# A change to a kernel

A Trainium2 kernel in Tile for eight cores. Each change is traced through the code before it is run; then its result is given, and at the end why.

## The inputs

From the reference program:

~~~python
D_MODEL = 1024
BATCH = 1
SEQ = 256
DEPTH = 2
D_FF = 2816
NORM_EPS = 1e-6
FFN_RES_WEIGHT = 0.5
GM_WIDTH = 512
GM_GROUPS = 4
GM_CHUNK = 128
RET_HEADS = 4
RET_DK = 64
RET_DV = 128
RET_CHUNK = 128
NSA_HEADS = 8
NSA_KV = 2
NSA_REP = NSA_HEADS // NSA_KV
NSA_DH = 64
CMP_LEN = 32
CMP_STRIDE = 16
CMP_HIDDEN = 128
SLC_BLOCK = 64
N_SELECT = 16
WINDOW = 512
Q_BLOCK = 128
N_NSA_BRANCH = 3
N_MIXERS = 3
MIX_WIDTH = 512
IN_SPLITS = (GM_WIDTH, GM_WIDTH, RET_HEADS * RET_DK, RET_HEADS * RET_DK, RET_HEADS * RET_DV, RET_HEADS * RET_DV, NSA_HEADS * NSA_DH, 6 * NSA_KV * NSA_DH, N_NSA_BRANCH * NSA_HEADS)
D_IN = sum(IN_SPLITS)
BIG = 1e9
NEG = -1e30
kernel_name = 'hybrid_gmlp_retention_nsa_macaron'
_first_inputs = setup_float32
_narrow_inputs = setup_float32
~~~

The reference program's inputs, by name, type and shape, before any split over the cores:

~~~text
x: bfloat16 [1, 256, 1024]
ffn1_norm: bfloat16 [2, 1024]
ffn1_w1: bfloat16 [2, 1024, 5632]
ffn1_w2: bfloat16 [2, 2816, 1024]
mix_norm: bfloat16 [2, 1024]
w_in: bfloat16 [2, 1024, 3864]
gm_ln_g: bfloat16 [2, 512]
gm_ln_b: bfloat16 [2, 512]
gm_ws: bfloat16 [2, 4, 128, 128]
gm_bs: bfloat16 [2, 4, 128]
ret_gn_g: bfloat16 [2, 512]
ret_gn_b: bfloat16 [2, 512]
cmp_pos: bfloat16 [2, 2, 32, 64]
cmp_w1: bfloat16 [2, 2, 2048, 128]
cmp_w2: bfloat16 [2, 2, 128, 64]
w_branch_out: bfloat16 [2, 3, 512, 1024]
w_merge_gate: bfloat16 [2, 1024, 3072]
b_merge_gate: bfloat16 [2, 3072]
w_o: bfloat16 [2, 1024, 1024]
ffn2_norm: bfloat16 [2, 1024]
ffn2_w1: bfloat16 [2, 1024, 5632]
ffn2_w2: bfloat16 [2, 2816, 1024]
final_norm: bfloat16 [1024]
~~~

## The kernel

This version passes the check below. Parts that the changes do not touch are left out, as marked.

~~~python
from concourse import bass, mybir
A = mybir.AluOpType
F = mybir.ActivationFunctionType
X = mybir.AxisListType.X
BF = mybir.dt.bfloat16
F32 = mybir.dt.float32
ALL = ("core_a", "core_b", "hbm")
EPS = 1e-6
FC = 352
MJ = (118, 117, 117)
DEPTH = 5
EARLY = 1000
EAGER = 2000
WINDOW = 120
LEAD = 2500.0
SOON = 2000.0
WIN = 835
def input_shard_spec():
    return {
        "ffn1_w2": (None, ALL, None),
        "ffn2_w2": (None, ALL, None),
        "w_branch_out": (None, None, None, ALL),
        "w_o": (None, ALL, None),
        "gm_ln_g": (None, ALL),
        "gm_ln_b": (None, ALL),
        "ret_gn_g": (None, ALL),
        "ret_gn_b": (None, ALL),
    }
def kernel(tc, ins, outs):
    nc = tc.nc
    Kernel(tc, nc, ins, outs[0]).run()
TABLE = {F.Tanh: "exp", F.Exp: "exp"}
CUBE = 0.044715
ROOT = 0.7978845608028654
DATA, WAR, AFTER, TURN = 1, 2, 3, 4
LATENCY = {
    "PE": dict(PE=0, DVE=197, ACT=197, POOL=200, SP=200),
    "DVE": dict(PE=160, DVE=127, ACT=128, POOL=90, SP=150),
    "ACT": dict(PE=190, DVE=142, ACT=142, POOL=110, SP=150),
    "POOL": dict(PE=137, DVE=75, ACT=100, POOL=98, SP=150),
    "SP": dict(PE=0, DVE=0, ACT=0, POOL=0, SP=0),
}
def latency(kind, a, b):
    if kind == DATA:
        return LATENCY[a][b]
    return 0 if a == b else 100 if kind == TURN else 60
BANKS = {"A": 4, "B": 2, "C": 2}
def region(ap):
    size = mybir.dt.size(ap.dtype)
    dims = ap.ap
    if not isinstance(ap.offset, int):
        return ap.tensor.name, 0, 128, 0, 1 << 30
    ps, np_ = dims[0]
    p0, f0 = divmod(ap.offset, ps)
    if ap.tensor.name.startswith("win"):
        f0 %= WIN
        dims = dims[-1:] * 2
    hi = f0 + sum(s * (n - 1) for s, n in dims[1:]) + 1
    return ap.tensor.name, p0, p0 + np_, f0 * size, hi * size
def load_ns(in_):
    size = mybir.dt.size(in_.dtype)
    run, n = 1, 1
    for s, k in reversed(in_.ap):
        n *= k
        if s == run:
            run *= k
    return max(60, n * size / 337.0 * (2 if run * size < 512 else 1))
def overlap(a, b):
    return a[1] < b[2] and b[1] < a[2] and a[3] < b[4] and b[3] < a[4]
def cols(ap):
    n = 1
    for _, k in ap.ap[1:]:
        n *= k
    return n
class Op:
    __slots__ = ("eng", "cost", "lat", "calls", "reads", "writes", "preds", "succs", "table", "dma", "tail", "npred", "ready", "idx", "tiles", "end", "lead", "alts", "after", "pick", "go", "out", "fill")
    def __init__(self, eng, cost, lat, call, reads, writes):
        self.eng, self.cost, self.lat, self.calls = eng, cost, lat, [call]
        self.reads, self.writes = list(reads), list(writes)
        self.preds, self.succs = {}, []
        self.table = None
        self.dma = 0
        self.lead = 0.0
        self.after = ()
        self.out = None
        self.fill = 0
        self.alts = None
class Engine:
    def __init__(self, rec, name, real):
        self.rec, self.name, self.real = rec, name, real
    def __getattr__(self, method):
        def call(*args, **kw):
            self.rec.add(self.name, method, getattr(self.real, method), args, kw)
        return call
class Recorder:
    def __init__(self, nc):
        self.ops, self.avail, self.rotation = [], {}, {}
        self.real = nc
        self.tensor = Engine(self, "PE", nc.tensor)
        self.vector = Engine(self, "DVE", nc.vector)
        self.scalar = Engine(self, "ACT", nc.scalar)
        self.gpsimd = Engine(self, "POOL", nc.gpsimd)
        self.sync = Engine(self, "SP", nc.sync)
        self.fresh = True
        self.lead = 0.0
    def either(self, *fns):
        k = len(self.ops)
        for f in fns:
            f()
        ops = self.ops[k:]
        del self.ops[k + 1:]
        ops[0].alts = ops
    def cut(self):
        self.fresh = True
    def add(self, eng, method, fn, args, kw):
        args = list(args)
        isap = lambda a: hasattr(a, "tensor") and hasattr(a, "ap")
        out = kw["out"] if "out" in kw else args[0]
        ins = [a for a in (args if "out" in kw else args[1:]) if isap(a)]
        ins += [a for k, a in kw.items() if isap(a) and k not in ("out", "accum_out")]
        outs = [out] + ([kw["accum_out"]] if kw.get("accum_out") is not None else [])
        n = cols(out)
        lat, table, tin = 60, None, max([cols(a) for a in ins] + [n])
        if eng == "PE":
            cost, lat = max(13 + n * 0.5, 35), 170
            if method == "matmul" and ins[0].dtype == F32:
                cost *= 4
        elif method == "dma_start":
            cost, lat = 60, 2500
        elif eng == "DVE":
            ps = [str(a.tensor.name).startswith("ps") for a in ins]
            two = sum(cols(a) > 1 for a in ins) > 1 or method in ("bn_stats", "tensor_reduce")
            bf = all(a.dtype == BF for a in ins if cols(a) > 1)
            scal = sum(cols(a) == 1 for a in ins) if tin > 1 else 0
            rate = 0.55 if bf and (two or any(ps)) else 0.27 if bf else 1.06 if two or any(ps) else 0.55
            cost = 64 + 61 * scal + tin * rate
        elif eng == "ACT":
            per = sum(isap(kw.get(k)) for k in ("scale", "bias"))
            src = str(ins[0].tensor.name).startswith("ps")
            cost = (51 if src else 93) + 0.84 * tin + 93 * (per + len(outs) - 1)
            if method == "activation":
                table = TABLE.get(args[2])
        else:
            cost = 505 + 160 * (n - 1) if A.pow in args else 80 + tin * (3.8 if method == "tensor_scalar" else 2.5 if method == "tensor_tensor" else 1.1)
        call = lambda: fn(*args, **kw)
        reads, writes = [region(a) for a in ins], [region(a) for a in outs]
        if eng == "PE" and not self.fresh and self.ops and self.ops[-1].eng == "PE":
            last = self.ops[-1]
            if not kw.get("start", True) and last.writes[-1][0] == writes[0][0]:
                last.calls.append(call)
                last.cost += cost
                last.reads += reads
                last.writes += writes
                return
        self.fresh = False
        op = Op(eng, cost, lat, call, reads, writes)
        op.table = table
        op.lead = self.lead
        op.out = out if method == "matmul" and kw.get("start") and region(out)[1] == 0 and out.dtype == F32 and cols(out) > 8 else None
        self.ops.append(op)
    def send(self, call, dst, src, ns):
        op = Op("POOL", 80, 0, call, [region(src)], [region(dst)])
        op.dma = ns
        op.lead = self.lead
        self.ops.append(op)
    def tile(self, name, tag, bufs):
        self.rotation.setdefault(tag, []).append((name, bufs))
    def link(self, psum_tag):
        seen = {}
        touch = {}
        for i, op in enumerate(self.ops):
            op.idx = i
            op.ready = 0.0
            op.preds, op.succs = {}, []
            op.tiles = {r[0] for r in op.reads + op.writes}
            def dep(j, kind):
                if j != i:
                    op.preds[j] = min(op.preds.get(j, TURN), kind)
            for r in op.reads:
                bank = r[0] in psum_tag
                for q, j, w in seen.get(r[0], ()):
                    if w and (bank or overlap(q, r)):
                        dep(j, DATA)
                    elif bank and self.ops[j].eng != op.eng:
                        dep(j, TURN)
                for q, t in self.avail.get(r[0], ()):
                    if overlap(q, r):
                        op.ready = max(op.ready, t)
            for r in op.writes:
                bank = r[0] in psum_tag
                for q, j, w in seen.get(r[0], ()):
                    if overlap(q, r):
                        dep(j, DATA if w else WAR)
                    elif bank and self.ops[j].eng != op.eng:
                        dep(j, TURN)
            for o in op.after:
                dep(o.idx, AFTER)
            for r in op.reads:
                seen.setdefault(r[0], []).append((r, i, False))
            for r in op.writes:
                seen.setdefault(r[0], []).append((r, i, True))
            for t in op.tiles:
                touch.setdefault(t, []).append(i)
        for tag, tiles in self.rotation.items():
            for k in range(len(tiles)):
                name, bufs = tiles[k]
                if k >= bufs and name in touch:
                    old = touch.get(tiles[k - bufs][0], ())
                    for i in touch[name]:
                        for j in old:
                            if j < i:
                                self.ops[i].preds.setdefault(j, WAR)
        for op in self.ops:
            for j, kind in op.preds.items():
                self.ops[j].succs.append((op.idx, kind))
        for op in reversed(self.ops):
            extra = op.dma + 800 if op.dma else 0
            op.tail = op.cost + extra + max([latency(kind, op.eng, self.ops[k].eng) + self.ops[k].tail for k, kind in op.succs], default=0)
            op.npred = len(op.preds)
        for op in self.ops:
            op.tail += op.lead
        return touch
    def schedule(self, psum_tag):
        touch = self.link(psum_tag)
        left = {t: len(v) for t, v in touch.items()}
        held, opened = {}, {}
        banks = {t: [0.0] * n for t, n in BANKS.items()}
        free = {}
        table = None
        dma_free = 0.0
        ready = [op for op in self.ops if op.npred == 0]
        order = []
        while ready:
            best = None
            cand = []
            for op in ready:
                base = op.ready
                for t in op.tiles:
                    if t in psum_tag and t not in held:
                        bank = banks[psum_tag[t]]
                        base = max(base, min(bank)) if bank else 1e18
                pick = None
                for alt in op.alts or (op,):
                    s = max(free.get(alt.eng, 0.0), base)
                    if alt.table is not None and alt.table != table:
                        s = max(s, free.get("ACT", 0.0) + 1283)
                    if pick is None or s + alt.cost < pick[0] + pick[2].cost:
                        pick = (s, op, alt)
                cand.append(pick)
            first = min(c[0] for c in cand)
            assert first < 1e17, "no bank"
            near = [c for c in cand if c[0] <= first + WINDOW]
            lead = min(near, key=lambda c: (c[0], c[1].idx))[2].eng
            s, op, alt = max((c for c in near if c[2].eng == lead), key=lambda c: (c[1].tail, -c[1].idx))
            ready.remove(op)
            op.pick = alt
            order.append(op)
            for t in op.tiles:
                if t in psum_tag and t not in held:
                    b = banks[psum_tag[t]]
                    opened[t] = min(b)
                    b.remove(min(b))
                    held[t] = 0.0
            op.fill = 0
            if alt.eng == "PE" and op.out is not None:
                at = free.get("PE", 0.0)
                for t in op.tiles:
                    if t in held and held[t] == 0.0:
                        at = max(at, opened[t])
                op.fill = max(0, min(60, int((s - at - 250) / 75)))
            end = s + alt.cost
            free[alt.eng] = end
            if alt.table is not None:
                table = alt.table
            done = end
            if op.dma:
                op.go = max(end + 330, dma_free)
                dma_free = op.go + op.dma
                done = dma_free + (450 if op.dma > 300 else 330)
            op.end = end
            for t in op.tiles:
                left[t] -= 1
                if t in held:
                    held[t] = max(held[t], end + 60)
                    if left[t] == 0:
                        banks[psum_tag[t]].append(held[t])
            for k, kind in op.succs:
                nxt = self.ops[k]
                wait = done if op.dma and kind == DATA else end + latency(kind, alt.eng, nxt.eng)
                nxt.ready = max(nxt.ready, wait)
                nxt.npred -= 1
                if nxt.npred == 0:
                    ready.append(nxt)
        assert len(order) == len(self.ops)
        self.span = max(op.end for op in order)
        self.touch = touch
        return order
    def place(self, loads, start, before):
        busy = sorted((op.go, op.go + op.dma) for op in self.ops if op.dma > 100)
        t, times = start, []
        for o, i, r, ns in loads:
            old = self.touch.get(before.get(r[0]), ())
            t = max([t] + [self.ops[j].end + 1500 for j in old])
            for a, b in busy:
                if t < b and t + ns > a + 150:
                    t = b
            times.append(t)
            t += ns + 20
        return times
class Kernel:
    def __init__(self, tc, nc, ins, out):
        self.tc, self.nc, self.ins, self.out = tc, nc, ins, out
        self.uid = 0
        self.psum_tag = {}
        self.arrivals = []
        self.clock = 1600.0
    def name(self, s):
        self.uid += 1
        return f"{s}_{self.uid}"
    def run(self):
        from contextlib import ExitStack
        tc = self.tc
        with ExitStack() as es:
            self.cst = es.enter_context(tc.sbuf_pool(name="cst", bufs=1))
            self.wp = es.enter_context(tc.sbuf_pool(name="wp", bufs=1))
            self.xp = es.enter_context(tc.sbuf_pool(name="xp", bufs=1))
            self.wk = es.enter_context(tc.sbuf_pool(name="wk", bufs=2))
            self.ps = es.enter_context(tc.psum_pool(name="ps", bufs=1))
            self.body()
    def psum(self, shape, dt=F32, tag="A", bufs=4):
        t = self.ps.tile([128, 512], F32, tag=tag, bufs=bufs, name=self.name("ps" + tag))
        self.psum_tag[t[:].tensor.name] = tag
        n = 1
        for d in shape[1:]:
            n *= d
        if dt == BF:
            ap = t[:].bitcast(BF)[0:shape[0], 0:n]
        else:
            ap = t[0:shape[0], 0:n]
        return ap if len(shape) == 2 else ap.rearrange("p (a b) -> p a b", a=shape[1])
    def work(self, shape, dt, tag, bufs=2):
        t = self.wk.tile(shape, dt, tag=tag, bufs=bufs, name=self.name(tag))
        self.nc.tile(t[:].tensor.name, tag, bufs)
        return t
    def body(self):
        tc, nc, ins = self.tc, self.nc, self.ins
        cst, xp = self.cst, self.xp
        self.sp = nc.sync.partition_id()
        self.vp = nc.vector.partition_id()
        self.xr = [xp.tile([128, 1024], BF, name=f"xr{c}") for c in range(2)]
        nc.scalar.dma_start(out=self.xr[0][:], in_=ins["x"][0, 0:128, :])
        self.rows1 = cst.tile([24, 128], BF, name="rows1")
        nc.scalar.dma_start(out=self.rows1[0:8, :], in_=ins["ffn1_norm"][0, :].rearrange("(b P) -> b P", b=8))
        nc.scalar.dma_start(out=self.xr[1][:], in_=ins["x"][0, 128:256, :])
        nc.scalar.dma_start(out=self.rows1[8:24, :], in_=ins["mix_norm"].rearrange("l (b P) -> (l b) P", b=8))
        self.loads()
        R2 = range(2)
        self.ra = [[[xp.tile([128, 512], BF, name=f"ra{i}{c}{q}") for q in R2] for c in R2] for i in range(6)]
        self.ssb = [[xp.tile([128, 1], F32, name=f"ssb{i}{c}") for c in R2] for i in range(6)]
        self.xb = [[xp.tile([128, 1024], BF, name=f"xb{i}{c}") for c in R2] for i in range(6)]
        self.stb = [[xp.tile([128, 8, 6], F32, name=f"stb{l}{c}") for c in R2] for l in R2]
        self.hbb = [[xp.tile([128, 8, 8], BF, name=f"hbb{l}{c}") for c in R2] for l in R2]
        self.yb = [[[xp.tile([128, 4, 128], BF, name=f"yb{l}{n}{c}") for c in R2] for n in range(3)] for l in R2]
        def flat(t):
            return [u for s in t for u in flat(s)] if isinstance(t, list) else [t]
        shared = [t[:] for t in flat([self.ra, self.ssb, self.xb, self.stb, self.hbb, self.yb])]
        nsem = 2 * (4 * 6 + 2 * (1 + 1 + 3))
        with tc.collective(replica_groups=[list(range(8))], shared_outs=shared, sems=nsem) as cc:
            self.cc = cc
            self.isem = 0
            ET = mybir.EngineType
            rec = self.nc = Recorder(nc)
            self.compute()
            loads = [(o, i, region(o), load_ns(i)) for o, i in self.later]
            start = self.clock
            times = [start + 1000.0 * k for k in range(len(loads))]
            best = None
            for _ in range(12):
                rec.avail = self.avail()
                for (o, i, r, ns), t in zip(loads, times):
                    rec.avail.setdefault(r[0], []).append((r, t + ns + 1000))
                order = rec.schedule(self.psum_tag)
                times = rec.place(loads, start, self.before)
                if best is None or rec.span < best[0]:
                    best = (rec.span, order, times, [(op, op.pick, op.end, op.fill) for op in order])
            self.issue(loads, *best[1:])
    def issue(self, loads, order, times, picks):
        tc, nc = self.tc, self.nc.real
        ET = mybir.EngineType
        queue = [(t - (EAGER if k < self.nfirst else EARLY), o, i) for k, ((o, i, r, ns), t) in enumerate(zip(loads, times))]
        gates = []
        wait = mybir.DependencyInfo(mybir.DependencyClass.Sync, mybir.DependencyReason.DATA)
        with tc.manual_schedule(engines={ET.PE, ET.DVE, ET.Activation, ET.Pool, ET.SP}):
            for op, alt, end, fill in picks:
                while queue and queue[0][0] < end - alt.cost:
                    t, o, i = queue.pop(0)
                    one = nc.sync.dma_start(out=o, in_=i)
                    done = [g for g in gates if g[0] <= t]
                    if done:
                        tc.add_manual_dep(one.ins, max(done, key=lambda g: g[0])[1], wait, reason="turn")
                for _ in range(fill):
                    d = op.out if op.out.ndim == 2 else op.out[:, 0, :]
                    d = d[:, 0:min(128, cols(d))]
                    nc.tensor.matmul(d, self.ident[:, 0:d.shape[0]], self.ident[:, 0:cols(d)], start=True, stop=True)
                for call in alt.calls:
                    got = call()
                if alt.eng in ("PE", "DVE", "ACT") and got is not None:
                    gates.append((end, got.ins.name))
                    del gates[:-40]
            for t, o, i in queue:
                nc.sync.dma_start(out=o, in_=i)
    def send(self, dst, src, pattern, scatter=False, **sizes):
        cc = self.cc
        sem = cc.sems[self.isem]
        self.isem += 1
        def call():
            inc = cc.remote_dma_broadcast_einops(dst, src, remote_sem=sem, **{"rearrange" if scatter else "repeat": pattern}, sizes=sizes or None)
            cc.wait_inc(sem, inc, acquire=[dst])
        r = region(src)
        self.nc.send(call, dst, src, max(20, (r[2] - r[1]) * cols(src) * mybir.dt.size(src.dtype) * (1 if scatter else 8) / 360))
    def arrive(self, out, in_):
        ns = load_ns(in_)
        self.clock += ns * (1.35 if self.clock > 8500 else 1)
        self.arrivals.append((region(out), self.clock + 900))
    def avail(self):
        d = {}
        for r, t in self.arrivals:
            d.setdefault(r[0], []).append((r, t))
        for c in range(2):
            r = region(self.xr[c][:])
            d[r[0]] = [(r, 1700.0 + 800 * c)]
        r = region(self.rows1[:])
        d[r[0]] = [(r, 2600.0)]
        return d
    def loads(self):
        tc, nc, ins, sp = self.tc, self.nc, self.ins, self.sp
        self.w1, self.w2, self.mw = [], [], []
        recent = []
        smalls = []
        self.later = None
        self.depth = DEPTH
        def dma(out, in_, free=False):
            if self.later is not None:
                self.later.append((out, in_))
                if smalls:
                    self.later.append(smalls.pop(0))
                return
            one = nc.sync.dma_start(out=out, in_=in_)
            self.arrive(out, in_)
            if len(recent) >= self.depth and not free:
                tc.add_manual_dep(one.ins, recent[-self.depth].ins.name, mybir.DependencyInfo(mybir.DependencyClass.Sync, mybir.DependencyReason.DATA), reason="pace")
            if not free:
                recent.append(one)
                if smalls:
                    o, n = smalls.pop(0)
                    nc.sync.dma_start(out=o, in_=n)
                    self.arrive(o, n)
            return one
        def ffn(name, l, free=False):
            i = len(self.w1)
            w1 = self.wp.tile([128, 8, 704], BF, tag="w1", bufs=2, name=f"w1_{i}")
            w2 = self.wp.tile([128, 3, 1024], BF, tag="w2", bufs=2, name=f"w2_{i}")
            src = ins[name + "_w1"][l, :, :].rearrange("(b P) c -> P b c", b=8)
            for q in range(4):
                for half in range(2):
                    dma(out=w1[:, 2 * q:2 * q + 2, half * FC:(half + 1) * FC],
                        in_=src[:, 2 * q:2 * q + 2, bass.ds(sp * FC + half * 2816, FC)], free=free)
            s2 = ins[name + "_w2"][l, :, :]
            main = s2[0:351, :].rearrange("(m j) c -> m j c", j=3)
            for q in range(4):
                dma(out=w2[0:117, :, 256 * q:256 * q + 256], in_=main[:, :, 256 * q:256 * q + 256], free=free)
            dma(out=w2[117:118, 0, :], in_=s2[351:352, :], free=free)
            self.w1.append(w1)
            self.w2.append(w2)
        def mixer(l):
            m = {}
            win = self.wp.tile([128, 8, 835], BF, tag="win", name=f"win{l}")
            src = ins["w_in"][l, :, :].rearrange("(b P) c -> P b c", b=8)
            h64 = sp * 64
            g64 = (sp // 4) * 64
            r64 = (sp // 2) * 64
            offs = [
                3072 + (sp % 2) * 128 + g64,
                2560 + h64,
                1280 + r64,
                3328 + g64,
                1024 + r64,
                3584 + g64,
                2048 + h64,
                h64,
                3456 + g64,
                3712 + g64,
                1536 + h64,
                1536 + (sp // 2) * 128 + 64 - (sp % 2) * 64,
                512 + h64,
            ]
            def cols(*which):
                for i in which:
                    dma(out=win[:, :, 64 * i:64 * i + 64], in_=src[:, :, bass.ds(offs[i], 64)])
            cols(0, 1, 8, 9, 10, 11, 12)
            dma(out=win[:, :, 832:835], in_=src[:, :, bass.ds(3840 + sp * 3, 3)])
            cols(2, 3, 4, 5)
            cw1 = self.wp.tile([128, 16, 128], BF, tag="cw1", name=f"cw1{l}")
            csrc = ins["cmp_w1"].rearrange("l k (p q) h -> l q k p h", q=128)[l, :, :, :, :]
            for q in range(4):
                dma(out=cw1[:, 4 * q:4 * q + 4, :], in_=csrc[:, bass.ds(sp % 2, 1), 4 * q:4 * q + 4, :].rearrange("q k p h -> q (k p) h"))
            cw2 = self.wp.tile([128, 2, 64], BF, tag="cw2", name=f"cw2{l}")
            dma(out=cw2[:], in_=ins["cmp_w2"][l, :, :, :].rearrange("k h d -> h k d"))
            cols(6, 7)
            wmg = self.wp.tile([128, 8, 3, 128], BF, tag="wmg", name=f"wmg{l}")
            msrc = ins["w_merge_gate"][l, :, :].rearrange("(b P) (n c) -> P b n c", b=8, n=3)
            for n in range(3):
                for q in range(2):
                    dma(out=wmg[:, 4 * q:4 * q + 4, n, :], in_=msrc[:, 4 * q:4 * q + 4, n, bass.ds(sp * 128, 128)])
            wbo = self.wp.tile([128, 3, 4, 128], BF, tag="wbo", name=f"wbo{l}")
            for n in range(3):
                dma(out=wbo[:, n, :, :], in_=ins["w_branch_out"][l, n, :, :].rearrange("(P b) c -> P b c", b=4))
            wo = self.wp.tile([128, 1024], BF, tag="wo", name=f"wo{l}")
            dma(out=wo[:], in_=ins["w_o"][l, :, :])
            self.mw.append(dict(win=win, cw1=cw1, cw2=cw2, wmg=wmg, wbo=wbo, wo=wo))
        cst = self.cst
        self.rows = rows = cst.tile([48, 128], BF, name="rows")
        self.pos = cst.tile([32, 128], BF, name="pos")
        self.ws = cst.tile([128, 2, 128], BF, name="ws")
        self.bs = cst.tile([128, 2, 128], BF, name="bs")
        def small(out, in_):
            smalls.append((out, in_))
        ffn("ffn1", 0, free=True)
        self.nc.vector.memset(rows[:], 0.0)
        small(rows[16:32, :], ins["ffn2_norm"].rearrange("l (b P) -> (l b) P", b=8))
        small(rows[32:40, :], ins["ffn1_norm"][1, :].rearrange("(b P) -> b P", b=8))
        small(rows[40:48, :], ins["final_norm"].rearrange("(b P) -> b P", b=8))
        for l in range(2):
            small(rows[6 + 3 * l:9 + 3 * l, :], ins["b_merge_gate"][l, :].rearrange("(n c) -> n c", n=3)[:, bass.ds(sp * 128, 128)])
        small(rows[12:14, 0:64], ins["ret_gn_g"][:, :])
        small(rows[12:14, 64:128], ins["gm_ln_g"][:, :])
        small(rows[14:16, 0:64], ins["ret_gn_b"][:, :])
        small(rows[14:16, 64:128], ins["gm_ln_b"][:, :])
        for l in range(2):
            psrc = ins["cmp_pos"][l, :, :, :].rearrange("k (p two) d -> p k (two d)", two=2)
            small(self.pos[16 * l:16 * l + 16, :], psrc[:, bass.ds(sp % 2, 1), :].rearrange("p k q -> p (k q)"))
        for l in range(2):
            wsrc = ins["gm_ws"].rearrange("l g t s -> l t g s")[l, :, :, :]
            small(self.ws[:, l:l + 1, :], wsrc[:, bass.ds(sp // 2, 1), :])
            small(self.bs[:, l, :], ins["gm_bs"][l, bass.ds(sp // 2, 1), :].to_broadcast([128, 128]))
        self.later = []
        self.depth = 3
        mixer(0)
        self.nfirst = len(self.later)
        ffn("ffn2", 0)
        ffn("ffn1", 1)
        mixer(1)
        ffn("ffn2", 1)
        self.before = {}
        for t, n in ((self.w1, 2), (self.w2, 2)):
            for k in range(n, 4):
                self.before[t[k][:].tensor.name] = t[k - n][:].tensor.name
        for k, t in self.mw[1].items():
            self.before[t[:].tensor.name] = self.mw[0][k][:].tensor.name
    def constants0(self):
        nc, cst = self.nc, self.cst
        g, v = nc.gpsimd, nc.vector
        self.ones = cst.tile([128, 128], F32, name="onesf")
        v.memset(self.ones[:], 1.0)
        self.onesb = cst.tile([128, 128], BF, name="onesb")
        v.memset(self.onesb[:], 1.0)
        self.ident = cst.tile([128, 128], BF, name="ident")
        g.affine_select(out=self.ident[:], in_=self.onesb[:], pattern=[[1, 128]], compare_op=A.is_equal, fill=0.0, base=0, channel_multiplier=-1)
        self.identf = cst.tile([128, 128], F32, name="identf")
        g.affine_select(out=self.identf[:], in_=self.ones[:], pattern=[[1, 128]], compare_op=A.is_equal, fill=0.0, base=0, channel_multiplier=-1)
        self.mhalf = cst.tile([128, 1], F32, name="mhalf")
        v.memset(self.mhalf[:], -0.5)
        self.scratch = cst.tile([128, 1], F32, name="scratch")
        self.dj = cst.tile([128, 256], F32, name="dj")
        g.iota(self.dj[:], [[1, 256]], base=0, channel_multiplier=-1, allow_small_or_imprecise_dtypes=True)
        self.dist = cst.tile([128, 256], F32, name="dist")
        g.iota(self.dist[:], [[1, 256]], base=-128, channel_multiplier=-1, allow_small_or_imprecise_dtypes=True)
        self.dc = cst.tile([128, 2, 16], F32, name="dc")
        g.iota(self.dc[:], [[-128, 2], [16, 16]], base=31, channel_multiplier=-1, allow_small_or_imprecise_dtypes=True)
        self.maskrow = cst.tile([16, 128], F32, name="maskrow")
        g.affine_select(out=self.maskrow[:], in_=self.ones[0:16, :], pattern=[[1, 128]], compare_op=A.is_ge, fill=0.0, base=-31, channel_multiplier=0)
        self.scol = cst.tile([128, 1], F32, name="scol")
        v.memset(self.scol[0:64, :], 1.0)
        v.memset(self.scol[64:128, :], 0.125)
        tab = self.tab = cst.tile([128, 2, 8], F32, name="tab")
        import math
        for h in range(8):
            v.memset(tab[:, 0, h:h + 1], 2.0 ** -(h + 1))
        for r in range(4):
            v.memset(tab[:, 1, 2 * r:2 * r + 2], math.log(1.0 - 2.0 ** (-5.0 - r)))
    def constants(self):
        nc, cst, vp = self.nc, self.cst, self.vp
        g, v = nc.gpsimd, nc.vector
        tab = self.tab
        sel = cst.tile([128, 16], F32, name="self")
        v.tensor_reduce(sel[:], self.identf[:].rearrange("p (r t) -> p t r", r=8), X, A.add)
        self.sel = cst.tile([128, 16], BF, name="sel")
        v.tensor_scalar(self.sel[:], sel[:], 0.5, None, A.mult)
        dj, dist, dc = self.dj, self.dist, self.dc
        v.tensor_scalar(dj[:], dj[:], 0.0, None, A.max)
        sc = cst.tile([128, 2, 1], F32, name="sc")
        v.tensor_copy(sc[:], tab[:, :, bass.ds(vp, 1)])
        bf = cst.tile([128, 256], F32, name="biasf")
        v.tensor_scalar(bf[:], dist[:], sc[:, 0, :], None, A.mult)
        self.bias = cst.tile([128, 2, 256], BF, name="bias")
        g.affine_select(out=self.bias[:, 0, :], in_=bf[:], pattern=[[-1, 256]], compare_op=A.is_ge, fill=-1e30, base=128, channel_multiplier=1)
        v.tensor_copy(self.bias[:, 1, :], self.bias[:, 0, :])
        dcb = cst.tile([128, 2, 16], F32, name="dcb")
        v.tensor_scalar(dcb[:], dc[:], sc[:, 0, :], None, A.mult)
        self.biasc = cst.tile([128, 2, 16], BF, name="biasc")
        g.affine_select(out=self.biasc[:], in_=dcb[:], pattern=[[128, 2], [-16, 16]], compare_op=A.is_ge, fill=-1e30, base=-31, channel_multiplier=1)
        dex = cst.tile([128, 256], F32, name="dex")
        nc.scalar.activation(dex[:], dj[:], F.Exp, scale=sc[:, 1, :])
        self.decay = cst.tile([128, 256], F32, name="decay")
        g.affine_select(out=self.decay[:], in_=dex[:], pattern=[[1, 256]], compare_op=A.is_ge, fill=0.0, base=0, channel_multiplier=-1)
    def constants2(self):
        nc, cst = self.nc, self.cst
        g, v = nc.gpsimd, nc.vector
        pt = self.psum([128, 48], BF, tag="C", bufs=2)
        nc.tensor.transpose(pt, self.rows[:], self.ident[0:48, 0:48])
        self.V = cst.tile([128, 48], F32, name="V")
        v.tensor_copy(self.V[:], pt)
        self.Vh = cst.tile([128, 48], F32, name="Vh")
        v.tensor_scalar(self.Vh[:], self.V[:], 0.5, None, A.mult)
    def constants3(self):
# ... lines 626 to 629 left out
        self.posT = cst.tile([128, 32], BF, name="posT")
        v.tensor_copy(self.posT[:], pp)
        self.WgT = cst.tile([128, 2, 128], BF, name="WgT")
        self.BT = cst.tile([128, 2, 128], F32, name="BT")
        wm = cst.tile([128, 2, 128], BF, name="wm")
# ... lines 635 to 642 left out
    def pos_bias(self, l):
        nc = self.nc
        pch = self.psum([128, 1], tag="C", bufs=2)
        for q in range(16):
            nc.tensor.matmul(pch, self.mw[l]["cw1"][:, q, :], self.posT[:, 16 * l + q:16 * l + q + 1], start=q == 0, stop=q == 15)
        pb = self.cst.tile([128, 1], F32, name=f"pbias{l}")
        nc.scalar.activation(pb[:], pch, F.Copy, scale=0.5)
        self.pbias.append(pb)
    def scale_pow(self, c, ms):
        tm = self.work([128, 1], F32, f"rstd_tm{c}")
        self.nc.gpsimd.tensor_tensor(tm[:], ms, self.mhalf[:], A.pow)
        return tm
    def scale_rows(self, c, tm):
        nc = self.nc
        pb = self.psum([128, 128], F32, tag="C", bufs=2)
        nc.tensor.matmul(pb, tm[:].to_broadcast([128, 128]), self.identf[:], start=True, stop=True)
        bc = self.work([128, 128], F32, f"rstd_bc{c}")
        nc.either(lambda: nc.scalar.copy(bc[:], pb), lambda: nc.vector.tensor_copy(bc[:], pb))
        return bc
    def recv_scale(self, i, c):
        return self.scale_pow(c, self.ssb[i][c][:])
    def xv(self, i, c, b):
        return self.xb[i][c][:, b:1024:8]
    def glu(self, i, c, j, pa, pb, bc):
        nc = self.nc
        M = MJ[j]
# ... lines 669 to 679 left out
    def up_tile(self, i, c, j, xg):
        w1 = self.w1[i]
        M = MJ[j]
        p = self.psum([128, 2, 128], tag="A")
        for half in range(2):
            for b in range(8):
                self.nc.tensor.matmul(p[:M, half, :], w1[:, b, half * FC + j:half * FC + FC:3], xg(b), start=b == 0, stop=b == 7)
        return p
# ... lines 688 to 702 left out
    def scatter(self, k, c, terms):
        nc = self.nc
        for q in range(2):
            p = self.psum([128, 512], tag="A")
            for n, (lhs, rhs) in enumerate(terms):
                if n:
                    nc.cut()
                nc.tensor.matmul(p, lhs, rhs[:, 512 * q:512 * q + 512], start=n == 0, stop=n == len(terms) - 1)
            s = self.work([128, 512], BF, f"share{c}{q}", bufs=1)
            nc.either(lambda: nc.vector.tensor_copy(s[:], p), lambda: nc.scalar.copy(s[:], p))
            self.send(self.ra[k][c][q][:], s[:], "R (S a) f -> S (R a) f", scatter=True, a=16)
    def down(self, i, g, x):
        for c in range(2):
            self.nc.lead = LEAD * (1 - c)
            self.scatter(x, c, [(self.h[c][j][0:MJ[j], :], self.w2[i][0:MJ[j], j, :]) for j in range(3)])
            self.update(g, x, c)
# ... lines 719 to 746 left out
    def mixer(self, l, i):
# ... lines 748 to 751 left out
        D = [{}, {}]
        HH = self.work([128, 2, 16], BF, "HH", bufs=1)
        def w(c, key, shape, dt):
            t = self.work(shape, dt, f"{key}{c}", bufs=1)
            D[c][key] = t
            return t
        def gelu(c, key, out, h, rows, n):
            a, b = rows
            q = w(c, key + "q", [128, n], F32)
            if n > 16:
                sc.activation(q[a:b, :], h, F.Square, scale=2.0 * CUBE ** 0.5)
            else:
                v.scalar_tensor_tensor(q[a:b, :], h, 4.0 * CUBE, h, A.mult, A.mult)
            r = w(c, key + "r", [128, n], F32)
            v.scalar_tensor_tensor(r[a:b, :], q[a:b, :], 1.0, h, A.add, A.mult)
            sc.activation(q[a:b, :], r[a:b, :], F.Tanh, scale=2.0 * ROOT)
            v.scalar_tensor_tensor(out, q[a:b, :], 1.0, h, A.add, A.mult)
        def ttile(t, c):
            p = self.psum([128, 128], tag="A")
            for b in range(8):
                pe.matmul(p, win[:, b, 128 * t:128 * t + 128], self.xv(i, c, b), start=b == 0, stop=b == 7)
            return p
        def first(c):
# ... lines 775 to 784 left out
            TQ = w(c, "TQ", [128, 128], BF)
# ... lines 786 to 796 left out
            VV = w(c, "VV", [128, 256], BF)
# ... lines 798 to 805 left out
        def keys(c):
            bc = D[c]["bc"]
            p1 = ttile(1, c)
            K1 = w(c, "K1", [128, 128], BF)
            v.scalar_tensor_tensor(K1[:], p1, 0.125, bc[:], A.mult, A.mult)
            p2 = ttile(2, c)
            K2 = w(c, "K2", [128, 128], BF)
            v.scalar_tensor_tensor(K2[:], p2, self.scol[:], bc[:], A.mult, A.mult)
        def compress(c):
# ... lines 815 to 823 left out
            if c == 0:
                nxt = D[1]["t2"] = self.work([128, 144], BF, "t21", bufs=1)
                TQ = D[0]["TQ"]
                gp.tensor_copy(nxt[0:64, 0:16], TQ[0:64, 112:128])
                gp.tensor_copy(nxt[64:128, 0:15], TQ[0:64, 113:128])
        def gate_u(c):
            d = D[c]
            p3 = ttile(3, c)
            tg = w(c, "tg", [128, 128], F32)
            v.scalar_tensor_tensor(tg[:], p3, 0.5, d["bc"][:], A.mult, A.mult)
            gu = w(c, "gu", [128, 128], BF)
            gelu(c, "gu", gu[64:128, :], tg[64:128, :], (64, 128), 128)
            thg = w(c, "thg", [64, 128], F32)
            sc.activation(thg[:], tg[0:64, :], F.Tanh)
        def ret_scores(c):
            d = D[c]
            L = 128 * (c + 1)
            pr = self.psum([128, L], tag="A")
            for k in range(c + 1):
                pe.matmul(pr[:, 128 * k:128 * k + 128], D[c - k]["K1"][0:64, :], d["K2"][0:64, :], start=True, stop=True)
            SD = w(c, "SD", [128, L], BF)
            v.tensor_tensor(SD[:], pr, self.decay[:, 0:L], A.mult)
        def ret_values(c):
            d = D[c]
            py = d["py"] = self.psum([128, 128], tag="C", bufs=2)
            for k in range(c + 1):
                pe.matmul(py, d["SD"][:, 128 * k:128 * k + 128], D[c - k]["VV"][:, 128:256], start=k == 0, stop=k == c)
# ... lines 851 to 864 left out
        def normed(c):
            d = D[c]
            mv, rv = d["mv"], d["rv"]
            vn = w(c, "vn", [128, 64], BF)
            v.tensor_scalar(vn[:], d["gv"][:], mv[:, 0:1], rv[:, 0:1], A.subtract, A.mult)
            z = w(c, "z", [128, 64], BF)
            v.tensor_scalar(z[:], d["py"][:, 0:64], mv[:, 2:3], rv[:, 1:2], A.subtract, A.mult)
        def ab_pe(c):
            d = D[c]
            psv = d["psv"] = self.psum([128, 128], tag="C", bufs=2)
            pe.matmul(psv[64:128, :], d["vn"][:], self.WgT[:, l, :], start=True, stop=True)
            pz = d["pz"] = self.psum([64, 128], BF, tag="C", bufs=2)
            pe.transpose(pz, d["z"][:], self.ident[:])
# ... lines 878 to 891 left out
        def scores(c):
            d = D[c]
            Q = d["TQ"][64:128, :]
            L = 128 * (c + 1)
            ps = d["ps"] = self.psum([128, 2, L], tag="A")
            pe.matmul(ps, self.ident[:], self.bias[:, :, 256 - L:256], start=True, stop=False)
            for br, key in enumerate(("K1", "K2")):
                for k in range(c + 1):
                    pe.matmul(ps[:, br, 128 * k:128 * k + 128], Q, D[k][key][64:128, :], start=False, stop=br == 1 and k == c)
        def softmax(c):
            d = D[c]
            L = 128 * (c + 1)
            ps = d["ps"]
            nm = w(c, "nm", [128, 2], F32)
            v.tensor_reduce(nm[:], ps, X, A.max, negate=True)
            E = w(c, "E", [128, 2, L], BF)
            rs = w(c, "rs", [128, 2], F32)
            for br in range(2):
                sc.activation(E[:, br, :], ps[:, br, :], F.Exp, bias=nm[:, br:br + 1], accum_out=rs[:, br:br + 1])
# ... lines 911 to 926 left out
        def cmp_softmax(c):
            d = D[c]
            n = 15 if c else 7
            pc = d["pc"]
            nmc = w(c, "nmc", [128, 1], F32)
            v.tensor_reduce(nmc[:], pc[:, 0:n], X, A.max, negate=True)
            Ec = w(c, "Ec", [128, 16], BF)
            rsc = w(c, "rsc", [128, 1], F32)
            sc.activation(Ec[:, 0:n], pc[:, 0:n], F.Exp, bias=nmc[:], accum_out=rsc[:])
        def probs(c):
            d = D[c]
            L = 128 * (c + 1)
# ... lines 939 to 944 left out
            PP = w(c, "PP", [128, 2, L], BF)
# ... lines 946 to 957 left out
            PT = w(c, "PT", [128, 2, L], BF)
# ... lines 959 to 965 left out
        def values(c):
            d = D[c]
            n = 15 if c else 7
            po = self.psum([64, 128], tag="B", bufs=2)
            for br in range(2):
                for k in range(c + 1):
                    pe.matmul(po, D[k]["VV"][:, 64 * br:64 * br + 64], d["PT"][:, br, 128 * k:128 * k + 128], start=br == 0 and k == 0, stop=False)
            nc.cut()
            pe.matmul(po, d["vc"][0:n, :], d["PTc"][0:n, :], start=False, stop=True)
            yc = w(c, "yc", [64, 128], BF)
            nc.either(lambda: v.tensor_scalar(yc[:], po, 0.5, None, A.mult), lambda: sc.activation(yc[:], po, F.Copy, scale=0.5))
            self.send(self.yb[l][2][c][:], yc[:], "R (a b) f -> S (R a) b f", a=16, b=4)
        def gate_mm(c, ns):
            d = D[c]
            if "pg" not in d:
                d["pg"] = self.psum([128, 3, 128], tag="A")
            for n in ns:
                for b in range(8):
                    pe.matmul(d["pg"][:, n, :], wmg[:, b, n, :], self.xv(i, c, b), start=b == 0, stop=b == 7)
        def gate_tanh(c):
            d = D[c]
            tgm = w(c, "tgm", [128, 3, 128], F32)
            v.tensor_tensor(tgm[:], d["pg"], d["bc"][:].unsqueeze(1).to_broadcast([128, 3, 128]), A.mult)
            th = w(c, "th", [128, 3, 128], F32)
            for k in range(3):
                sc.activation(th[:, k, :], tgm[:, k, :], F.Tanh, scale=0.5, bias=self.Vh[:, 6 + 3 * l + k:7 + 3 * l + k])
# ... lines 992 to 1007 left out
        def out(c):
            self.scatter(i + 1, c, [(D[c]["mix"][:], wo)])
            self.update(self.V[:, 16 + 8 * l:24 + 8 * l], i + 1, c)
        def half(f, c, *a):
            nc.lead = LEAD * (1 - c)
            f(c, *a)
# ... lines 1014 to 1061 left out
    def warm(self, n):
        p = self.psum([128, 512], tag="B", bufs=2)
        for _ in range(n):
            self.nc.tensor.matmul(p[:, 0:128], self.ident[:], self.ident[:], start=True, stop=True)
    def first_up(self):
# ... lines 1067 to 1072 left out
        g1f = self.cst.tile([128, 24], F32, name="g1f")
# ... lines 1074 to 1079 left out
        for c in range(2):
            xg.append(self.xp.tile([128, 8, 128], BF, name=f"xg0{c}"))
# ... lines 1082 to 1099 left out
        ss = [self.cst.tile([128, 1], F32, name=f"ss0{c}") for c in range(2)]
# ... lines 1101 to 1106 left out
        for c in range(2):
            nc.lead = LEAD * (1 - c)
            ms = self.cst.tile([128, 1], F32, name=f"ms0{c}")
# ... lines 1110 to 1126 left out
    def compute(self):
# ... lines 1128 to 1150 left out
        for c in range(2):
            tm = self.recv_scale(i, c)
            o = self.xp.tile([128, 1024], BF, name=f"oo{c}")
# ... lines 1154 to 1166 left out
~~~

## The check

Each version is built for the chip and then run in the instruction-level simulator with its race detector on. The run must end, and the outputs must be finite and agree with the reference within bounds. A version can fail by a data race, a semaphore race, a deadlock, NaN or inf, wrong values, a read of memory that it has not written, or a refusal by the build. The simulator fills memory that was never written with NaN and refuses most reads of bytes that still belong to an earlier tile. Tile gives a tile its slot at its first write; tiles of one tag take their slots in the order in which the code first writes them, while other ready work may be reordered; a deadlock over slots is found when the kernel is built.

## Change 1, to the kernel above

~~~diff
--- before.py
+++ after.py
@@ -12,6 +12,7 @@
 EARLY = 1000
 EAGER = 2000
 WINDOW = 120
+QUEUE = 700
 LEAD = 2500.0
 SOON = 2000.0
 WIN = 835
@@ -274,7 +275,7 @@
                 table = alt.table
             done = end
             if op.dma:
-                op.go = max(end + 330, dma_free)
+                op.go = max(end + 330 + QUEUE, dma_free)
                 dma_free = op.go + op.dma
                 done = dma_free + (450 if op.dma > 300 else 330)
             op.end = end
@@ -392,7 +393,7 @@
         wait = mybir.DependencyInfo(mybir.DependencyClass.Sync, mybir.DependencyReason.DATA)
         with tc.manual_schedule(engines={ET.PE, ET.DVE, ET.Activation, ET.Pool, ET.SP}):
             for op, alt, end, fill in picks:
-                while queue and queue[0][0] < end - alt.cost:
+                while queue and (queue[0][0] < end - alt.cost or any(overlap(r, region(o)) for _, o, _ in queue for r in op.reads if r[0] == region(o)[0])):
                     t, o, i = queue.pop(0)
                     one = nc.sync.dma_start(out=o, in_=i)
                     done = [g for g in gates if g[0] <= t]
~~~

### Trace

1. Hunks in order.
   - Hunk 1 adds a module constant `QUEUE = 700`. No buffer is touched.
   - Hunk 2, in `schedule`: `op.go = max(end + 330 + QUEUE, dma_free)`. It alters modelled send times, and through them `done`, the op order, `op.fill` and the `busy` list in `place`.
   - Hunk 3, in `issue`: the `while` also pops loads while any queued load overlaps a read of the op about to be issued. It touches the point at which the loads are emitted and the manual deps. No shape, tag, semaphore or tile size changes.

2. Names. Does `QUEUE` collide with the local `queue`? Case differs. The generator `for _, o, _ in queue for r in op.reads` has its own scope, so it does not disturb the loop's `t, o, i`. `overlap` gets two five-tuples, as `region` returns; the name test precedes it. Queue entries are `(t, o, i)`, three fields, matching the unpacking. Closed.

3. Hunk 2 by numbers. A send ending at 20000 with an idle queue had go 20330; now 21030. With dma 400, done moves from 21180 to 21880. Successors with `kind == DATA` get ready 700 later and may be ordered differently. Is a semaphore reassigned? `sem = cc.sems[self.isem]` is taken while `compute()` records, before scheduling, so each send keeps its semaphore, and all cores build one order. The wait and its increment stay together in `call`.

4. Can the new order break a slot? For work tiles, `self.ops[i].preds.setdefault(j, WAR)` puts every touch of the tile `bufs` back ahead. For PSUM, `b.remove(min(b))` opens a tile only when a bank is in the list, and banks return at `left[t] == 0`. Tag A therefore never has more than four tiles open in the issued order, B and C never more than two. Fill matmuls are issued directly before their op, into that op's own region, and the op then starts with `start=True`, which overwrites, as the Trainium skill's PSUM page says of the first matmul. Could `assert first < 1e17, "no bank"` trip? Tag C holds `py`, `psv` and `pz`; `ab_send` and `norms` are left out, so this stays a small open risk.

5. Can a load be issued after its reader? `times = rec.place(...)` runs after `rec.schedule`, and `best` stores that order with the newer times. A reader was ready at old t + ns + 1000; its load is issued at new t − 1000 or, for the first ones, t − 2000. If the new t is later by more than about ns + 2000, the time test alone would leave the load behind its reader. The 700 ns shift can provoke this. The second half of the condition closes it: before the op's calls run, entries are popped until none overlaps its reads.

6. Is the overlap test complete? A `win` reader `win[:, b, 128*t:128*t+128]` reduces by `f0 %= WIN` to columns 128t onward; load i gives 64i to 64i+64. Tile t=0 forces loads 0 and 1; the last, columns 832 to 835, is forced by its own reader. For `w1`, load regions span both rows, so they err towards more pops. Merged matmuls append with `last.reads += reads`, so all eight b are included. Small loads (`rows`, `posT` sources, `ws`, `bs`) are in the same queue. For `either`, the test uses the first alternative's reads; the printed alternatives read the same data.

7. Does a forced early pop take a slot too soon? `w1_2` takes the slot of `w1_0`, and normally `self.ops[j].end + 1500` keeps its load behind the old readers. A forced pop occurs only when a reader of that load, or of a later one, is next. Readers of `w1_2` follow the first FFN, a mixer and the second FFN through the exchanged state; for mixer 1 weights two FFNs lie between. Chunk 0 has only a 2500 lead, so old chunk 1 readers trail by far less than that distance. Entries popped ahead belong to earlier stages.

8. Manual deps on a forced pop: t lies ahead, so `done` may contain every kept gate, and the latest end is chosen. Every gate was appended after its instruction was issued, so SP waits only on earlier code; no edge points forward. First trip: `gates` is empty and the `if done` test skips. After the last op, the trailing loop drains the rest, none of which is read.

9. Weighing. No certain fault was found. The riskiest new access is a weight read whose load was timed later than the reader; the added `any(overlap(...))` closes it. What remains is the bank assertion and unseen chains at a different order. The forecast is a pass.

Verdict before the run: it passes the check (chance of passing: 83 in 100).

### Result

The version passed the check.

## Why change 1 passed

A near version read memory that it had not written, or went out of bounds:

~~~text
concourse.bass_interp.WorkerFailure: Worker process crashed during simulation: 1 (exit code 1), 2 (exit code 1), 3 (exit code 1), 4 (exit code 1), 5 (exit code 1), 6 (exit code 1), 7 (exit code 1), 8 (exit code 1)
Worker 1 raised RuntimeError: Attempt to read data for sbuf tensor cw11_151 (id: 26) accessed memory that's potentially conflicting with
- cw10_141 (line 504, id: 16)
(The other workers' errors are in this exception's `raised`, and on stderr.)
~~~

From that version to this one:

~~~diff
--- before.py
+++ after.py
@@ -394,5 +394,5 @@
         with tc.manual_schedule(engines={ET.PE, ET.DVE, ET.Activation, ET.Pool, ET.SP}):
             for op, alt, end, fill in picks:
-                while queue and queue[0][0] < end - alt.cost:
+                while queue and (queue[0][0] < end - alt.cost or any(overlap(r, region(o)) for _, o, _ in queue for r in op.reads if r[0] == region(o)[0])):
                     t, o, i = queue.pop(0)
                     one = nc.sync.dma_start(out=o, in_=i)
~~~

The place that could most easily break is a weight read emitted before its load. Without the added test, `issue` pops loads from modelled times alone, while the op order came from the previous round's times (`times = rec.place(...)` follows `rec.schedule`). The load is an SP `dma_start` outside the recorder, so no `preds` edge binds its reader to it; `ready` is only an estimate.

The near version has `QUEUE` but only `queue[0][0] < end - alt.cost`. Its message says `cw11_151` was read from memory that may still belong to `cw10_141`: a layer-1 `cw1` read met the old tile's bytes, which fits its load not yet being emitted.

The message names no instruction. Likely it is `pos_bias(1)`, whose matmuls read only `cw1` and `posT` and so wait for no exchanged state; `compress`, partly left out, may read `cw1` too.

This version adds `any(overlap(r, region(o)) ...)`: before an op's calls run, the queue is popped until no queued load overlaps its reads. The tile's loads, its first write among them, are then emitted ahead of the read, and Tile orders them. The rule comes from the code and the message: a read must follow, in emitted order, the load that fills it.

On a chip. No chip run of this version is shown, and a pass in the simulator leaves that open.

The trace in hindsight. Step 5 decided it: new times can leave a load behind its reader, and the added condition closes that. The figures of steps 3 and 5 recount correctly: 20330 to 21030, 21180 to 21880, and about ns + 2000.

Step 7 is false in part: "for mixer 1 weights two FFNs lie between". `pos_bias` reads `cw1` and `posT` alone, so no FFN data holds it back. Besides the `posT` copy, only modelled times and a free tag C bank do: `place` puts the load 1500 after the old tile's last modelled touch, and the reader is ready `ns + 1000` after that load, with times from an earlier round. A forced pop ahead of old readers is therefore not excluded by dependence; the run shows it did no harm in this order. The step's last sentence, "Entries popped ahead belong to earlier stages", is false too: most `win` loads of the same mixer stand ahead of its `cw1` loads in the queue, so a forced pop for `cw1` can also emit entries of the reader's own stage.

The result also settles step 4's doubt about the bank assertion and the left-out `ab_send` and `norms`.

To carry over. When a change shifts modelled times in a scheduler that emits loads separately from compute, check that each read is emitted after its load by a test on the bytes, and look first at reads that depend on weights alone.
